# A change to a kernel

A Trainium2 kernel in Tile. Each change is traced through the code before it is run; then its result is given, and at the end why.

## The inputs

From the reference program:

~~~python
D_MODEL = 1024
BATCH = 1
SEQ = 2048
DEPTH = 2
DEC_BATCH = 1
DEC_SEQ = 512
PAST_LEN = 128
N_EVEN = (DEPTH + 1) // 2
N_ODD = DEPTH // 2
A_HEAD_DIM = 128
A_W = D_MODEL // 2
A_HEADS = A_W // A_HEAD_DIM
B_KEY_DIM = 64
B_VAL_DIM = 128
B_HEADS = (D_MODEL // 2) // B_VAL_DIM
B_K_W = B_HEADS * B_KEY_DIM
B_V_W = B_HEADS * B_VAL_DIM
GK_RANK = 16
GLA_GATE_NORM = 16.0
C_HEAD_DIM = 64
C_W = D_MODEL // 2
C_HEADS = C_W // C_HEAD_DIM
C_KV_HEADS = C_HEADS // 4
C_GROUP = C_HEADS // C_KV_HEADS
C_KV_W = C_KV_HEADS * C_HEAD_DIM
WINDOW = 128
ATT_BLOCK = 128
ROPE_THETA = 10000.0
D_HEAD_DIM = 64
D_W = D_MODEL // 2
D_HEADS = D_W // D_HEAD_DIM
W_RANK = 32
A_RANK = 32
RWKV_LN_EPS = 64e-5
CHUNK = 64
ALPHA = (2 * DEPTH) ** 0.25
BETA = (8 * DEPTH) ** -0.25
EV_SIZES = (A_W, A_W, A_W, A_W, A_W, B_K_W, B_K_W, B_V_W, GK_RANK, GK_RANK, B_V_W)
EV_IN = sum(EV_SIZES)
D_SIZES = (D_W, D_W, D_W, W_RANK, W_RANK, A_RANK, D_W)
D_SLAB = sum(D_SIZES)
OD_IN = sum(OD_SIZES)
~~~

The reference program's inputs, by name, type and shape:

~~~text
x_prompt: float32 [1, 2048, 1024]
x_sample: float32 [1, 512, 1024]
c_prompt: float32 [1, 1024]
c_sample: float32 [1, 1024]
ev_w_mod: float32 [1, 1024, 3072]
ev_b_mod: float32 [1, 3072]
ev_w_in: float32 [1, 1024, 4128]
hgrn_lb_logits: float32 [2, 2, 512]
hgrn_norm: float32 [1, 512]
gla_w_gk: float32 [1, 2, 16, 256]
gla_b_gk: float32 [1, 2, 256]
gla_norm: float32 [1, 512]
ev_w_out: float32 [1, 1024, 1024]
ev_ln_g: float32 [1, 1024]
ev_ln_b: float32 [1, 1024]
od_w_mod: float32 [1, 1024, 3072]
od_b_mod: float32 [1, 3072]
od_w_in: float32 [1, 1024, 3424]
swa_sink: float32 [1, 8]
rwkv_mix: float32 [1, 2, 2144]
rwkv_w0: float32 [1, 2, 512]
rwkv_w_w2: float32 [1, 2, 32, 512]
rwkv_a0: float32 [1, 512]
rwkv_a_w2: float32 [1, 32, 512]
rwkv_k_k: float32 [1, 512]
rwkv_k_a: float32 [1, 512]
rwkv_r_k: float32 [1, 512]
rwkv_ln_w: float32 [1, 512]
rwkv_ln_b: float32 [1, 512]
od_w_out: float32 [1, 1024, 1024]
od_ln_g: float32 [1, 1024]
od_ln_b: float32 [1, 1024]
~~~

## The kernel

This version passes the check below. Parts that the changes do not touch are left out, as marked.

~~~python
import math
from contextlib import ExitStack
import numpy as np
import concourse.bass as bass
import concourse.tile as tile
from concourse import mybir
from concourse._compat import with_exitstack
F32 = mybir.dt.float32
F32R = mybir.dt.float32r
I32 = mybir.dt.int32
BF16 = mybir.dt.bfloat16
AF = mybir.ActivationFunctionType
ALU = mybir.AluOpType
PSUM = bass.MemoryType.PSUM
DRAM = bass.MemoryType.DRAM
D = 1024
KT = 8
NB = 512
CH = 128
# ... lines 20 to 32 left out
class Common:
    def __init__(self, ctx, tc, a, seqs):
# ... lines 35 to 39 left out
        for s, (o, n) in enumerate(seqs):
            self.blk_seq += [s] * (n // NB)
        nc = self.nc
        self.const = ctx.enter_context(tc.tile_pool(name="const", bufs=1))
        self.dram = ctx.enter_context(tc.tile_pool(name="dram", bufs=1, space=DRAM))
# ... lines 45 to 48 left out
        self.ident = self.load_const("ident", [128, 128])
        self.ones = self.const.tile([128, 128], F32, name="onesm")
        nc.vector.memset(self.ones, 1.0 / 128.0)
    def add(self, lane, gen):
        self.lanes.setdefault(lane, []).append(gen)
    def tick(self, n=1):
        for _ in range(n):
            for q in list(self.lanes.values()):
                while q:
# ... lines 58 to 62 left out
    def urgent(self, gen, offset):
        while True:
            with self.tc.high_priority(offset):
                try:
                    next(gen)
                except StopIteration:
                    return
            yield
    def drain(self, lane=None):
        while any(self.lanes.get(lane, []) if lane else [x for q in self.lanes.values() for x in q]):
# ... lines 73 to 76 left out
    def pool(self, ctx, name, bufs=1, side=None):
        return ctx.enter_context(self.tc.tile_pool(name=name, bufs=bufs, side=side, reuse_waits="tile"))
# ... lines 79 to 90 left out
    def tt(self, out, a, b, op, eng=None):
        (eng or self.nc.vector).tensor_tensor(out=out, in0=a, in1=b, op=op)
# ... lines 93 to 100 left out
    def mm(self, out, lhsT, rhs, start=True, stop=True):
        self.nc.tensor.matmul(out=out, lhsT=lhsT, rhs=rhs, start=start, stop=stop)
    def tr(self, out, in_):
        n = in_.shape[0]
        self.nc.tensor.transpose(out, in_, self.ident[0:n, 0:n])
# ... lines 106 to 114 left out
    def proj(self, w, h, ticks=1):
        hi, lo, n = w
        hh, hl = h
        ps = self.pp.tile([128, NB], F32, tag="pp", name="pp")
        for k in range(KT):
            if k in (0, 3, 6):
                self.tick(ticks)
            self.mm(ps[0:n], hi[:, k, 0:n], hh[:, k], start=(k == 0), stop=False)
            self.mm(ps[0:n], hi[:, k, 0:n], hl[:, k], start=False, stop=False)
            self.mm(ps[0:n], lo[:, k, 0:n], hh[:, k], start=False, stop=(k == KT - 1))
        return ps
    def mod_init(self):
        nc, a = self.nc, self.a
        S = len(self.seqs)
        c = self.const.tile([128, KT, S], F32, name="cT")
        nc.sync.dma_start(out=c, in_=a["cT"])
        self.cs = self.const.tile([128, KT, S], F32, name="cS")
        self.act(self.cs, c, AF.Sigmoid)
        self.tt(self.cs, c, self.cs, ALU.mult)
        self.mod = [self.const.tile([128, 24, S], F32, name=f"mod{l}") for l in range(2)]
        self.bmT = [self.load_const(f"bmodT{l}", [128, 24]) for l in range(2)]
    def mod_tiles(self, l, w, t0, nt):
        S = len(self.seqs)
        ps = self.pt.tile([128, nt, S], F32, tag="t", name="mps")
        for t in range(nt):
            for k in range(KT):
                self.mm(ps[:, t], w[:, k, t * 128:t * 128 + 128], self.cs[:, k], start=(k == 0), stop=(k == KT - 1))
        self.tt(self.mod[l][:, t0:t0 + nt], ps, self.bmT[l][:, t0:t0 + nt].unsqueeze(2).to_broadcast([128, nt, S]), ALU.add)
# ... lines 143 to 168 left out
    def gate_rows(self, l, pool):
# ... lines 170 to 172 left out
        for s in range(len(self.seqs)):
            g = pool.tile([128, 1024], F32, name=f"gt{s}")
            for hf in range(2):
                ps = self.psum()
                for j in range(4):
                    k = 4 * hf + j
                    dg = pool.tile([128, 128], F32, tag="dg", bufs=2, name="dg")
                    self.ts(dg, self.ident, self.mod[l][:, 16 + k, s:s + 1], None, ALU.mult)
                    self.mm(ps[:, j * 128:(j + 1) * 128], ones, dg)
                self.act(g[:, hf * NB:(hf + 1) * NB], ps, AF.Identity, bias=1.0)
            out.append(g)
        return out
    def out_proj(self, l, o_scr, x_src, emit_tile):
        tc, nc, a = self.tc, self.nc, self.a
        with ExitStack() as ctx:
# ... lines 188 to 205 left out
            for b in range(self.nblk):
# ... lines 207 to 211 left out
                for t in range(4):
                    tok = b * NB + t * 128
                    sl = slice(t * 128, t * 128 + 128)
# ... lines 215 to 218 left out
                    for hf in range(2):
                        cs = slice(hf * NB, hf * NB + NB)
                        ps = self.pp.tile([128, NB], F32, tag="pp", name="pp")
                        for k in range(KT):
                            if k in (0, 4):
                                self.tick()
                            self.mm(ps, oh[:, k, sl], whi[k][:, cs], start=(k == 0), stop=False)
                            self.mm(ps, oh[:, k, sl], wlo[k][:, cs], start=False, stop=False)
                            self.mm(ps, ol[:, k, sl], whi[k][:, cs], start=False, stop=(k == KT - 1))
                        self.tt(y[:, cs], ps, gt[s][:, cs], ALU.mult)
                        self.stt(y[:, cs], xt[:, cs], ALPHA, y[:, cs], ALU.mult, ALU.add)
                        nc.vector.bn_stats(st[:, hf], y[:, cs])
                    self.add("L", self.ln_tail(b, t, y, st, lng, lnb, emit_tile, (wk, sm)))
            self.drain()
    def ln_tail(self, b, t, y, st, lng, lnb, emit_tile, pools):
# ... lines 234 to 241 left out
        h = slice(0, 512)
        g = slice(512, 1024)
# ... lines 244 to 249 left out
class Even(Common):
# ... lines 251 to 258 left out
    def even_layer(self, mk_emit):
# ... lines 260 to 264 left out
        with ExitStack() as ctx:
# ... lines 266 to 269 left out
            self.rp = self.pool(ctx, "rp")
# ... lines 271 to 336 left out
        return self.wk.tile([128, n], dt, tag=tag, bufs=bufs, name=tag)
    def rt(self, tag):
        return self.rp.tile([128, NB], F32, tag=tag, bufs=5 if tag in ("qb", "dS") else 6, name=tag)
    def decay(self, lf, rows, rev, b, bc, cols, nch0):
# ... lines 341 to 350 left out
        self.tt(bc[rows].rearrange("p (c t) -> p c t", t=CH), b3,
                b3[:, :, mid:mid + 1].to_broadcast([bs.shape[0], 4, CH]), ALU.subtract)
        nc.vector.tensor_copy(cols[rows, nch0:nch0 + 4, 0], b3[:, :, mid])
        nc.vector.tensor_copy(cols[rows, nch0:nch0 + 4, 1], bc[rows].rearrange("p (c t) -> p c t", t=CH)[:, :, end])
    def silu_from(self, ps, out, tag="sg"):
# ... lines 356 to 358 left out
    def att(self, kf, qf, kb, qb):
        nc = self.nc
        at = self.wk.tile([128, 4, 128], F32, tag="at", bufs=1, name="at")
        bA, bB = self.abuf
        H = 64
        pa = self.pt.tile([128, 4, 128], F32, tag="t", name="pa")
        pb = self.pt.tile([128, 4, 64], F32, tag="t", name="pb")
        for c in range(4):
# ... lines 367 to 369 left out
            A, B, W = slice(o, o + H), slice(o + H, o + CH), slice(o, o + CH)
            self.mm(pa[0:H, c], kf[:, A], qf[:, W])
            self.mm(pa[H:CH, c], kb[:, B], qb[:, W])
            self.mm(pb[0:H, c], kb[:, A], qb[:, A])
            self.mm(pb[H:CH, c], kf[:, B], qf[:, B])
        mA = self.mask_a[:].bitcast(I32).unsqueeze(1).to_broadcast([128, 4, 64])
        mB = self.mask_b[:].bitcast(I32).unsqueeze(1).to_broadcast([128, 4, 64])
# ... lines 377 to 379 left out
        nc.scalar.copy(at[0:H, :, H:CH], pa[0:H, :, H:CH])
        nc.scalar.copy(at[H:CH, :, 0:H], pa[H:CH, :, 0:H])
# ... lines 382 to 385 left out
    def tok_major(self, src, tag, eng):
        ps = self.psum()
        for c in range(4):
            self.tr(ps[:, c * CH:(c + 1) * CH], src[:, c * CH:(c + 1) * CH])
        t = self.wt(tag)
        (self.nc.scalar.copy if eng == "a" else self.nc.vector.tensor_copy)(t, ps)
        return t
    def post(self, o, col, b):
# ... lines 394 to 399 left out
        ps = self.psum()
        self.mm(ps, self.ones, sq)
        rs = self.wt("sq2")
        self.act(rs, ps, AF.Ln, bias=self.eps6)
# ... lines 404 to 418 left out
    def hgrn(self, h):
        nc, a = self.nc, self.a
        W = [self.w_tile(a["w0"], h * 640 + 128 * j, 128) for j in range(5)]
        nch = self.T // CH
        cols = [self.sm.tile([128, nch, 2], F32, tag=f"cl{d}", name=f"cl{d}") for d in range(2)]
        every = slice(0, 128)
        for s, (o0, n) in enumerate(self.seqs):
            live, state = {}, {"z": None, "done": False}
            b0, b1 = o0 // NB, (o0 + n) // NB
            for b in range(b0, b1):
# ... lines 429 to 431 left out
                E, K, Q = {}, {}, {}
# ... lines 433 to 450 left out
                nc.scalar.copy(vT, ps)
# ... lines 452 to 454 left out
                for d in range(2):
                    Q[d] = self.wt("q0", bufs=2) if d == 0 else qb
                    self.stt(Q[d], q, self.nol[:, d, h:h + 1], E[d], ALU.mult, ALU.mult)
# ... lines 458 to 461 left out
                self.add("P", self.hgrn_block(h, b, c0, K, Q, vT, oT, dSb, cols, state, b == b1 - 1))
            self.add("B", self.hgrn_back(h, b0, b1, live, cols, state))
    def hgrn_block(self, h, b, c0, K, Q, vT, oT, dSb, cols, state, last):
# ... lines 465 to 471 left out
        at = yield from self.att(K[0], Q[0], K[1], Q[1])
        for d in range(2):
            p = self.psum()
            for c in range(4):
                sl = slice(c * CH, c * CH + CH)
                self.mm(p[:, sl], kt[d][:, sl], vtok[:, sl])
            if d == 0:
                dsf = self.wt("dsf")
                nc.scalar.copy(dsf, p)
            else:
                nc.scalar.copy(dSb, p)
            yield
        po = self.po.tile([128, NB], F32, tag="o", name="po")
        for c in range(4):
            sl = slice(c * CH, c * CH + CH)
# ... lines 487 to 496 left out
            self.mm(po[:, sl], vtok[:, sl], at[:, c], start=True, stop=z is None)
            if z is not None:
                self.mm(po[:, sl], st, Q[0][:, sl], start=False, stop=True)
            state["z"] = zn
            yield
        nc.scalar.copy(oT, po)
# ... lines 503 to 505 left out
    def hgrn_back(self, h, b0, b1, live, cols, state):
        nc = self.nc
        while not state["done"]:
            yield
        z = None
        for b in reversed(range(b0, b1)):
# ... lines 512 to 514 left out
            for c in reversed(range(4)):
                cc = b * 4 + c
                sl = slice(c * CH, c * CH + CH)
                em, eg = cols[1][:, cc, 0:1], cols[1][:, cc, 1:2]
                zn = self.wk.tile([128, 128], F32, tag="zb", bufs=2, name="zb")
                if z is not None:
# ... lines 521 to 525 left out
                    self.mm(po[:, sl], st, qb[:, sl])
# ... lines 527 to 529 left out
            w = slice(0, 3 * CH) if lastb else slice(0, NB)
# ... lines 531 to 533 left out
    def gla(self, h):
# ... lines 535 to 538 left out
        W = [self.w_tile(a["w0"], base + 128 * j, 128) for j in range(3)]
        nch = self.T // CH
        cols = self.sm.tile([128, nch, 2], F32, tag="cl0", name="cl0")
        HF = (slice(0, 64), slice(64, 128))
        for s, (o0, n) in enumerate(self.seqs):
            live, state = {}, {"done": False}
            b0, b1 = o0 // NB, (o0 + n) // NB
            for b in range(b0, b1):
# ... lines 547 to 550 left out
                if h == 0:
# ... lines 552 to 554 left out
                    nc.scalar.copy(zl[64:96], zl[0:32])
# ... lines 556 to 560 left out
                nc.scalar.copy(vT, ps)
                pz = self.psum()
                self.mm(pz, self.gw[:, h * 128:h * 128 + 128], zl)
# ... lines 564 to 590 left out
    def gla_block(self, h, k, q, vT, oT, dS, state, last):
# ... lines 592 to 596 left out
        at = yield from self.att(k[0:64], q[0:64], k[64:128], q[64:128])
        p = self.psum()
        for c in range(4):
            sl = slice(c * CH, c * CH + CH)
            self.mm(p[:, sl], kt[:, sl], vtok[:, sl])
        nc.scalar.copy(dS, p)
        yield
        po = self.po.tile([128, NB], F32, tag="o", name="po")
        for c in range(4):
            sl = slice(c * CH, c * CH + CH)
            self.mm(po[:, sl], vtok[:, sl], at[:, c])
        nc.scalar.copy(oT, po)
        if last:
            state["done"] = True
        yield
    def gla_back(self, h, b0, b1, live, cols, state):
        nc = self.nc
        HF = (slice(0, 64), slice(64, 128))
        while not state["done"]:
            yield
        z = [None, None]
        for i in range(4 * (b1 - b0)):
            for d in range(2):
                rows = HF[d]
                c = 4 * b0 + i if d == 0 else 4 * b1 - 1 - i
                zn = self.wk.tile([128, 128], F32, tag=f"zg{d}", bufs=2, name="zg")
                dS = live[c // 4][2].rearrange("p (c v) -> p c v", v=CH)[rows, c % 4]
                em, eg = cols[rows, c, 0:1], cols[rows, c, 1:2]
                if z[d] is None:
                    self.ts(zn[rows], dS, eg, None, ALU.mult)
                    nc.vector.memset(dS, 0.0)
                else:
                    self.stt(zn[rows], z[d][rows], em, dS, ALU.mult, ALU.add)
                    self.ts(zn[rows], zn[rows], eg, None, ALU.mult)
                    self.act(dS, z[d][rows], AF.Copy, scale=em)
                z[d] = zn
            if i % 2:
                yield
        for b in range(b0, b1):
            oT, qd, dS = live[b]
            po = self.po.tile([128, NB], F32, tag="o", name="po")
            for c in range(4):
                sl = slice(c * CH, c * CH + CH)
                self.mm(po[:, sl], dS[:, sl], qd[:, sl])
            self.tt(oT, po, oT, ALU.add)
            yield from self.post(oT, 4 + h, b)
def odd_cols():
    out = []
    for g in range(2):
        out += list(range(256 * g, 256 * g + 256))
        out += list(range(512 + 64 * g, 512 + 64 * g + 64))
        out += list(range(640 + 64 * g, 640 + 64 * g + 64))
        out += list(range(768 + 256 * g, 768 + 256 * g + 256))
    base = 1280
    sw = list(range(64, 128)) + list(range(0, 64))
    for p in range(4):
        for off, perm in ((0, None), (512, None), (1024, sw), (1632, sw)):
            o = base + off + 128 * p
            out += [o + j for j in (perm or range(128))]
    out += list(range(base + 1536, base + 1632))
    return np.array(out)
RC = 64
# ... lines 659 to 664 stand in the diff
        nc = self.nc
        self.x1_scr = self.dram.tile([self.T, 1024], F32, name="x1_scr")
        self.h1_scr = self.dram.tile([self.nblk, 2, 128, KT, NB], F32, name="h1_scr")
        def emit(b, t, y, pools):
            wk, sm = pools
            s = self.blk_seq[b]
            tok = b * NB + t * 128
            nc.sync.dma_start(out=self.x1_scr[tok:tok + 128, :], in_=y)
            h = wk.tile([128, KT, 128], F32, tag="h1", bufs=1, name="h1")
            hh = wk.tile([128, KT, 128], F32R, tag="h1h", bufs=1, name="h1h")
            hl = wk.tile([128, KT, 128], F32R, tag="h1l", bufs=1, name="h1l")
            for hf in range(2):
                ps = self.psum()
                for j in range(4):
                    k = hf * 4 + j
                    self.tr(ps[:, j * 128:(j + 1) * 128], y[:, k * 128:(k + 1) * 128])
                for j in range(4):
                    k = hf * 4 + j
                    sc, sh = self.mod[1][:, 8 + k, s:s + 1], self.mod[1][:, k, s:s + 1]
                    if hf == 0:
                        self.act(h[:, k], ps[:, j * 128:(j + 1) * 128], AF.Identity, bias=sh, scale=sc)
                    else:
                        self.ts(h[:, k], ps[:, j * 128:(j + 1) * 128], sc, sh, ALU.mult, ALU.add)
                yield
            self.act(hh, h, AF.Copy)
            self.tt(hl, h, hh, ALU.subtract, nc.gpsimd)
            ts = slice(t * 128, t * 128 + 128)
            nc.sync.dma_start(out=self.h1_scr[b, 0, :, :, ts], in_=hh[:].bitcast(F32))
            nc.sync.dma_start(out=self.h1_scr[b, 1, :, :, ts], in_=hl[:].bitcast(F32))
            yield
        return emit
    def get_h1(self, b):
        hh = self.hp.tile([128, KT, NB], F32R, tag="hh", name="hh")
        hl = self.hp.tile([128, KT, NB], F32R, tag="hl", name="hl")
        self.nc.sync.dma_start(out=hh[:].bitcast(F32), in_=self.h1_scr[b, 0])
        self.nc.sync.dma_start(out=hl[:].bitcast(F32), in_=self.h1_scr[b, 1])
        return hh, hl
    def rwkv_consts(self):
        nc, a = self.nc, self.a
        self.mixv = self.load_const("mix", [128, 17, 2])
        self.mixc = self.const.tile([128, 17], F32, name="mixc")
        self.tt(self.mixc, self.mixv[:, :, 0], self.mixv[:, :, 1], ALU.add)
        self.ts(self.mixc, self.mixc, -1.0, 1.0, ALU.mult, ALU.add)
        self.rv = self.load_const("rvec", [128, 8, 4])
        self.omka = self.const.tile([128, 4], F32, name="omka")
        self.ts(self.omka, self.rv[:, 4], -1.0, 1.0, ALU.mult, ALU.add)
        self.bones = self.load_const("bones", [128, 128])
        self.swones = self.load_const("swones", [128, 128])
        self.tiny = self.cst("k8ln2", 8.0 * math.log(2.0))
        self.eps64 = self.cst("eps64", 64e-5)
        nb = self.nblk
        self.z_scr = self.dram.tile([4, 2, nb, 128, 8, 256], F32, name="z_scr")
        self.v_scr = self.dram.tile([4, 2, nb, 64, 8, 128], F32, name="v_scr")
        self.g_scr = self.dram.tile([4, nb, 128, NB], F32, name="g_scr")
        self.bv_scr = self.dram.tile([4, nb, 128, NB], F32, name="bv_scr")
        self.l_scr = self.dram.tile([nb, 3, 96, NB], F32, name="l_scr")
        self.aq_scr = self.dram.tile([2, nb, 128, 4, NB], F32, name="aq_scr")
# ... lines 722 to 730 left out
    def layer1_proj(self):
        tc, nc, a = self.tc, self.nc, self.a
        T = self.T
        with ExitStack() as ctx:
            mkp = lambda n, b: ctx.enter_context(tc.tile_pool(name=n, bufs=b, space=PSUM, reuse_waits="tile"))
# ... lines 736 to 741 left out
            cp = self.pool(ctx, "cp1")
            lw = cp.tile([96, 3, 512], F32R, name="lw_s")
# ... lines 744 to 751 left out
            rst = cp.tile([128, 8, 65], BF16, name="rst65")
# ... lines 753 to 756 left out
            for d in range(2):
                t = cp.tile([128, 8, 65], F32, name=f"sf{d}")
# ... lines 759 to 763 left out
            for p, al in passes:
                rj = [] if p is None else ([4] if p == 0 else []) + [1, 0, 2, 3]
                W = {}
# ... lines 767 to 771 left out
                for s, (o0, n) in enumerate(self.seqs):
                    prev = None
                    for b in range(o0 // NB, (o0 + n) // NB):
                        h = self.get_h1(b)
                        z = {}
                        while self.rows_out > 1:
                            self.tick()
                        for j in rj:
# ... lines 780 to 782 left out
                            nc.scalar.copy(t[0:m, 1:NB + 1], ps[0:m])
# ... lines 784 to 789 left out
                        if prev is not None and rj:
                            self.add("R", self.rwkv_rows(p, *prev))
                            self.rows_out += 1
                        prev = (b, z)
                        for g, j in al:
                            while len(self.lanes.get("R", [])) > 3:
# ... lines 796 to 799 left out
                            nc.scalar.copy(x, ps)
                            self.add("R", self.attn_rows(g, b, j, x))
                    if rj:
                        for j, t in prev[1].items():
                            nc.gpsimd.memset(t[:, NB + 1:NB + 2], 0.0)
                        self.add("R", self.rwkv_rows(p, *prev))
                        self.rows_out += 1
            self.drain()
    def attn_rows(self, g, b, j, x):
# ... lines 809 to 819 left out
        sw = self.tmp()
        for r in range(0, m, 32):
            o = r + 32 if r % 64 == 0 else r - 32
            nc.sync.dma_start(out=sw[o:o + 32], in_=x[r:r + 32])
# ... lines 824 to 827 left out
        if j == 2:
            vp = self.psum()
            for c in range(4):
                self.tr(vp[:, c * 128:(c + 1) * 128], x[:, c * 128:(c + 1) * 128])
            vt = self.tmp()
            v4 = vt[:, 0:256].rearrange("p (c j) -> p c j", j=64)
            nc.scalar.copy(v4, vp.rearrange("p (c j) -> p c j", j=128)[:, :, 64:128])
# ... lines 835 to 839 left out
        self.tt(sw[0:m], sw[0:m], sin[0:m], ALU.mult)
        yield
        self.tt(xc[0:m], xc[0:m], sw[0:m], ALU.add)
# ... lines 843 to 847 left out
        for i, t in enumerate((hi, lo)):
# ... lines 849 to 865 left out
        return self.wk.tile([128, n], dt, tag=tag, bufs=bufs, name=tag)
    def tmp(self):
        return self.wk.tile([128, NB], F32, tag="tmp", bufs=TMP1, name="tmp")
    def rwkv_rows(self, p, b, z):
# ... lines 870 to 872 left out
        H0, H1 = slice(0, 64), slice(64, 128)
        if p == 0:
# ... lines 875 to 883 left out
            for j in range(3):
                r = slice(32 * j, 32 * j + 32)
# ... lines 886 to 896 left out
        ps = self.psum()
        self.mm(ps, self.bones, sq)
# ... lines 899 to 904 left out
        for j in range(3):
# ... lines 906 to 908 left out
            self.mm(ps, self.lw[:, j, p * 128:p * 128 + 128], t)
# ... lines 910 to 927 left out
        nc.scalar.copy(X2[H0], km[H0])
        nc.scalar.copy(X1[H1], km[H1])
# ... lines 930 to 934 left out
        ps = self.psum()
        self.mm(ps, self.swones, t)
# ... lines 937 to 942 left out
        for d in range(2):
            db = b if d == 0 else fb
            view = (lambda t: c64(t)) if d == 0 else (lambda t: c64(t)[:, ::-1, ::-1])
            G = self.wk.tile([128, 8, 65], F32, tag="G", bufs=1, name="G")
            fl = lambda t: t[:].rearrange("p c t -> p (c t)")
            nc.vector.tensor_tensor_scan(fl(G), fl(self.rst65), fl(self.sfb[d]), 0.0, ALU.mult, ALU.add)
            e1 = self.wk.tile([128, 8, 65], F32, tag="e1", bufs=1, name="e1")
            self.act(e1, G, AF.Exp, scale=-DEC)
            e2 = self.wk.tile([128, 8, 64], F32, tag="e2", bufs=1, name="e2")
            self.act(e2, G[:, :, 1:65], AF.Exp, scale=DEC)
            vv = v
            if d == 1:
                vv = self.tmp()
                nc.scalar.copy(vv, v[:, ::-1])
            yield
            nc.vector.tensor_copy(self.ecol[:, p, d, db * 8:db * 8 + 8], e1[:, :, 64])
            Z = self.wk.tile([128, 8, 256], F32, tag="Z", bufs=1, name="Z")
            self.tt(Z[:, :, 0:64], view(kk), e1[:, :, 0:64], ALU.mult)
            self.tt(Z[:, :, 64:128], view(r), e1[:, :, 1:65], ALU.mult, nc.gpsimd)
            self.tt(Z[:, :, 128:192], view(X1), e2, ALU.mult)
            self.tt(Z[:, :, 192:256], view(X2), e2, ALU.mult)
            nc.sync.dma_start(out=self.z_scr[p, d, db], in_=Z)
            yield
            vp = self.psum()
            for c in range(4):
                self.tr(vp[:, c * 128:(c + 1) * 128], vv[:, c * 128:(c + 1) * 128])
            vt = self.tmp()
            nc.scalar.copy(vt, vp)
            v4 = vt.rearrange("p (c j) -> p c j", j=128)
            for o in range(2):
                nc.sync.dma_start(out=self.v_scr[p, d, db, :, o::2], in_=v4[64 * o:64 * o + 64])
            yield
        self.rows_out -= 1
    def layer1_core(self):
        tc, nc, a = self.tc, self.nc, self.a
        with ExitStack() as ctx:
            cp = self.pool(ctx, "cp2")
            lp = self.pool(ctx, "lp2")
            self.wk = self.pool(ctx, "wk2", bufs=2)
            self.ap = self.pool(ctx, "ap2", bufs=2)
            mkp = lambda n, b: ctx.enter_context(tc.tile_pool(name=n, bufs=b, space=PSUM, reuse_waits="tile"))
            pg, pr, pT, pc = mkp("pg", 1), mkp("pr", 1), mkp("pT", 2), mkp("pc", 1)
            self.pa = mkp("pa", 2)
            self.pt = pr
            mk = cp.tile([128, 2, 64], F32, name="mk")
            nc.sync.dma_start(out=mk, in_=a["mk"])
            mS = mk[:, 0:1].to_broadcast([128, 4, 64])
            mI = mk[:, 1:2].to_broadcast([128, 4, 64])
            mb = cp.tile([128, 4, 16], F32, name="mkb")
            nc.sync.dma_start(out=mb, in_=a["mkb"])
            M0, M1, MO = (mb[:, i:i + 1].to_broadcast([128, 8, 16]) for i in range(3))
            ME = [mb[:, 3:4, i:i + 1].to_broadcast([128, 8, 16]) for i in range(2)]
            Q = (slice(0, 64), slice(64, 128))
            B1, B2 = (slice(0, 32), slice(64, 96)), (slice(32, 64), slice(96, 128))
            NS = 4
            every = slice(0, 128)
            def zeroed(name, shape, eng):
                t = cp.tile(shape, F32, name=name)
                eng.memset(t, 0.0)
# ... lines 1002 to 1017 stand in the diff
                    for i in range(n // NB):
# ... lines 1019 to 1107 stand in the diff
                nc.sync.dma_start(out=TC, in_=tms[n % 2][d].rearrange("c p t -> p c t"))
                yield
                small = lambda tag: lp.tile([128, 8, 32], F32, tag=tag, bufs=2, name=tag)
                te, tt, xs = small("TE"), small("TT"), small("XS")
                for i in range(2):
                    self.tt(te[:, :, 16 * i:16 * i + 16], TC, ME[i], ALU.mult)
                nc.vector.transpose(out=tt, in_=te)
                x = pT.tile([128, 8, 32], F32, tag="t", name="px")
                for c in range(8):
                    for g in range(4):
                        q = slice(32 * g, 32 * g + 32)
                        self.mm(x[q, c], LO[q, c], tt[q, c])
                nc.scalar.copy(xs, x)
                yield
                y = pT.tile([128, 8, 32], F32, tag="t", name="py")
                for c in range(8):
                    for g in range(4):
                        q = slice(32 * g, 32 * g + 32)
                        self.mm(y[q, c], xs[q, c], te[q, c])
                self.tt(te, te, y, ALU.add)
# ... lines 1128 to 1134 stand in the diff
                    for i in range(2):
                        self.mm(x[B2[i], c], OF[B1[i], c], tt[B1[i], c])
                xs = small("XS")
                nc.scalar.copy(xs[B2[0]], x[B2[0]])
                nc.vector.tensor_copy(xs[B2[1]], x[B2[1]])
                yield
                y = pT.tile([128, 8, 32], F32, tag="t", name="py")
                for c in range(8):
                    for i in range(2):
                        self.mm(y[B1[i], c], xs[B2[i], c], te[B2[i], c])
                nc.scalar.copy(tl[B1[0], :, B2[0]], y[B1[0]])
                nc.vector.tensor_copy(tl[B1[1], :, B2[1]], y[B1[1]])
                yield
                for hf in range(2):
                    GB, R, rho, sw = data.pop((n, d, hf))
                    t1 = pT.tile([128, 4, 128], F32, tag="t", name="t1")
                    for c in range(4):
                        self.mm(t1[:, c], tl[:, 4 * hf + c], R[:, c])
# ... lines 1153 to 1158 stand in the diff
                        q, o = Q[hd], Q[1 - hd]
                        f = pT.tile([128, 4, 128], F32, tag="t", name="fin")
                        for c in range(4):
                            self.mm(f[:, c], sw[hd][:, c], GB[hd][:, c])
                        self.tt(RX[q, :, 0:64], f[q, :, 0:64], rho[q], ALU.add)
                        self.tt(RX[q, :, 64:128], f[q, :, 64:128],
# ... lines 1165 to 1171 stand in the diff
            rx = {}
            S0 = [None, None]
            ns = [0, 0]
            acc = set()
            acc_scr = self.dram.tile([2, self.nblk, 128, NB], F32, name="acc_scr")
            def chain(n, d):
                p, b, first = steps[n]
                if first:
                    S0[d] = None
                od = self.wk.tile([128, NB], F32, tag=f"od{d}", bufs=1, name="od")
                o4 = od.rearrange("p (c t) -> p c t", t=RC)
                if d == 1:
                    o4 = o4[:, ::-1, ::-1]
                for hf in range(2):
                    while (n, d, hf) not in rx:
                        yield
                    RX, OH = rx.pop((n, d, hf))
                    for c in range(4):
                        k = c % 2
                        if k == 0:
                            po = pc.tile([128, 4, 64], F32, tag=f"c{d}", name="chain")
                            skips = 0
                        ss = SS[d][ns[d] % 2]
                        ns[d] += 1
                        skip = S0[d] is None
                        if not skip:
                            self.mm(po[:, k:3:2 - k], S0[d], RX[:, c].rearrange("p (a b) -> p a b", b=64))
                            self.tt(ss[Q[1], Q[0]], po[Q[1], 2], OH[Q[1], c, 64:128], ALU.add)
                            self.tt(ss[Q[0], Q[1]], po[Q[0], 2], OH[Q[0], c, 64:128], ALU.add)
                        else:
                            nc.vector.tensor_copy(ss[Q[1], Q[0]], OH[Q[1], c, 64:128])
# ... lines 1203 to 1209 stand in the diff
                        gc = b * 8 + 4 * hf + c
                        self.act(s0, tp, AF.Copy, scale=self.ecol[:, p, d, gc:gc + 1])
                        S0[d] = s0
                        yield
# ... lines 1214 to 1219 stand in the diff
                    while len(self.lanes.get("post", [])) > 1:
                        yield
                    o1 = self.wk.tile([128, NB], F32, tag="oacc", bufs=2, name="oacc")
                    nc.sync.dma_start(out=o1, in_=acc_scr[p % 2, nb_])
                    yield
                    yield
                    self.tt(o1, od, o1, ALU.add, nc.gpsimd)
                    self.add("post", self.rwkv_post(p, nb_, o1))
                else:
                    nc.sync.dma_start(out=acc_scr[p % 2, nb_], in_=od)
                    acc.add((p, nb_))
                yield
            self.add("X", self.attention())
            for n in range(N):
# ... lines 1234 to 1241 stand in the diff
        t1 = lambda: self.wk.tile([128, NB], F32, tag="ptmp", bufs=3, name="ptmp")
        ps = self.psum()
        self.mm(ps, self.bmean, o)
        c = t1()
        self.tt(c, o, ps, ALU.subtract)
        sq = t1()
        self.act(sq, c, AF.Square)
        yield
        ps = self.psum()
        self.mm(ps, self.bmean, sq)
        self.act(sq, ps, AF.Ln, bias=self.eps64)
        self.act(sq, sq, AF.Exp, scale=-0.5)
        g = t1()
        nc.sync.dma_start(out=g, in_=self.bv_scr[p, b])
        yield
        yield
        self.tt(c, c, sq, ALU.mult)
        self.ts(c, c, self.rv[:, 6, p:p + 1], self.rv[:, 7, p:p + 1], ALU.mult, ALU.add)
        yield
        self.tt(c, c, g, ALU.add, nc.gpsimd)
        g = t1()
        nc.sync.dma_start(out=g, in_=self.g_scr[p, b])
        yield
        self.tt(c, c, g, ALU.mult, nc.gpsimd)
        yield
        self.out_split(c, 4 + p, b)
        yield
    def attention(self):
        nc, a, ap = self.nc, self.a, self.ap
        msk = ap.tile([128, 384], F32, tag="amask", bufs=1, name="amask")
        nc.sync.dma_start(out=msk, in_=a["amask"])
        snk = ap.tile([128, 8], F32, tag="sink", bufs=1, name="sink")
        nc.sync.dma_start(out=snk, in_=a["sink"])
        nsk = ap.tile([128, 8], F32, tag="nsink", bufs=1, name="nsink")
        self.ts(nsk, snk, -1.0, None, ALU.mult)
        u = 0
        for g in range(2):
            for s, (o0, n) in enumerate(self.seqs):
                for b in range(o0 // NB, (o0 + n) // NB):
                    while self.stepA < 2 * u:
                        yield
                    u += 1
                    yield from self.attend(g, b, o0, o0 + n, msk, snk, nsk)
    def attend(self, g, b, s0, s1, msk, snk, nsk):
        nc, ap = self.nc, self.ap
        w0, w1 = max(b * NB - 128, s0), min(b * NB + NB + 128, s1)
        K = ap.tile([128, 2, 768], F32R, tag="kw", bufs=1, name="kw")
        nc.sync.dma_start(out=K[:, :, 0:w1 - w0].bitcast(F32), in_=self.ak_scr[g, :, :, w0:w1])
        V = ap.tile([128, 6, 64], F32, tag="vw", bufs=1, name="vw")
        nc.sync.dma_start(out=V[:, 0:(w1 - w0) // 128], in_=self.av_scr[g, :, w0 // 128:w1 // 128])
        yield
        for qt in range(4):
            t = b * NB + qt * 128
            k0, k1 = max(t - 128, s0), min(t + 256, s1)
            m0, nk, nt = k0 - (t - 128), k1 - k0, (k1 - k0) // 128
            ts = slice(qt * 128, qt * 128 + 128)
# ... lines 1298 to 1303 left out
            P = []
            yield
            for hd in range(4):
                ps = self.pa.tile([128, 384], F32, tag="s", name="score")
                for i in range(2):
                    self.mm(ps[:, 0:nk], q[:, hd], K[:, i, k0 - w0:k1 - w0], start=(i == 0), stop=(i == 1))
                sp = ap.tile([128, 384], F32, tag="sp", name="sp")
                h = 4 * g + hd
                nc.vector.tensor_tensor_reduce(sp[:, 0:nk], ps[:, 0:nk], msk[:, m0:m0 + nk], -0.125,
                                               nsk[:, h:h + 1], ALU.add, ALU.min, nm[:, hd:hd + 1])
                pr = ap.tile([128, 384], F32, tag="pr", bufs=5, name="pr")
                nc.scalar.activation(out=pr[:, 0:nk], in_=sp[:, 0:nk], func=AF.Exp, bias=nm[:, hd:hd + 1],
                                     scale=-1.0, accum_out=den[:, hd:hd + 1])
                P.append(pr)
                if hd % 2:
# ... lines 1319 to 1326 left out
            for hd in range(4):
                pr = P[hd]
                self.ts(pr[:, 0:nk], pr[:, 0:nk], rd[:, hd:hd + 1], None, ALU.mult)
                pt = self.pa.tile([128, 384], F32, tag="s", name="pt")
                for i in range(nt):
                    self.tr(pt[:, i * 128:(i + 1) * 128], pr[:, i * 128:(i + 1) * 128])
                pT = ap.tile([128, 384], F32, tag="pT", name="pT")
                nc.scalar.copy(pT[:, 0:nk], pt[:, 0:nk])
                yield
                r = slice(64 * (hd % 2), 64 * (hd % 2) + 64)
                for i in range(nt):
                    self.mm(po[r, hd // 2], V[:, (k0 - w0) // 128 + i], pT[:, i * 128:(i + 1) * 128],
# ... lines 1339 to 1345 left out
            for i, t in enumerate((yh, yl)):
# ... lines 1347 to 1362 left out
def prep(inputs, tp=2048, ts=512):
# ... lines 1364 to 1366 left out
    x = np.concatenate([g["x_prompt"][0][:tp], g["x_sample"][0][:ts]], 0)
# ... lines 1368 to 1371 left out
    r["ident"] = np.eye(128, dtype=np.float32)
# ... lines 1373 to 1399 left out
    sw = np.concatenate([np.arange(64, 128), np.arange(64)])
    pr = lambda v: v.reshape(4, 128).T
    ps = lambda v: v.reshape(4, 128)[:, sw].T
    r["rvec"] = f(np.stack([pr(g["rwkv_w0"][0][0]), pr(g["rwkv_w0"][0][1]), pr(g["rwkv_a0"][0]), pr(g["rwkv_k_k"][0]),
                            pr(g["rwkv_k_a"][0]), pr(g["rwkv_r_k"][0]), ps(g["rwkv_ln_w"][0]),
# ... lines 1405 to 1407 left out
    hd = np.arange(128) // 64
    r["bones"] = f((hd[:, None] == hd[None]).astype(np.float32))
    r["swones"] = f((hd[:, None] != hd[None]).astype(np.float32))
# ... lines 1411 to 1424 left out
    wo = g["od_w_out"][0].copy()
    rows = np.arange(1024)
    for p in range(4):
        o = 512 + 128 * p
        rows[o:o + 128] = o + sw
# ... lines 1430 to 1445 left out
~~~

## The check

Each version is built for the chip and then run in the instruction-level simulator with its race detector on. The run must end, and the outputs must be finite and agree with the reference within bounds. A version can fail by a data race, a semaphore race, a deadlock, NaN or inf, wrong values, a read of memory that it has not written, or a refusal by the build. The simulator fills memory that was never written with NaN and refuses most reads of bytes that still belong to an earlier tile. Tile gives a tile its slot at its first write; tiles of one tag take their slots in the order in which the code first writes them, while other ready work may be reordered; a deadlock over slots is found when the kernel is built. The race detector takes semaphore waits and drains, with what follows from them, as order. Queue order serves between TensorE's matmuls and transposes, except in the row-tile case below; on another engine it does not order a compute instruction's write after an earlier compute instruction's read, whatever the distance. It also counts as data races, when nothing orders them, two engines on one PSUM bank and 32-partition quadrant, reads included; two matmuls from different row tiles of one tiling mode into one bank and quadrant; and two Pool instructions in which different Q7 cores both read or both write the same 16 partitions, the cores being counted from each operand's start partition. A wait on an engine's compute instruction covers its earlier compute instructions. Most reads of SBUF or PSUM bytes last written under another tensor's name are refused, padding included.

## Change 1, to the kernel above

~~~diff
--- before.py
+++ after.py
@@ -659,6 +659,7 @@
 TMP1 = 8
 COSB = 1
 PRI = (1000, 3000, 2000)
+INVP = False
 DEC = math.exp(-0.5)
 class Odd(Even):
     def odd_emit(self):
@@ -1002,16 +1003,10 @@
                 return t
             TL = [zeroed(f"TL{d}", [128, 8, 128], nc.vector) for d in range(2)]
             SS = [[zeroed(f"SS{d}{i}", [128, 128], nc.vector) for i in range(2)] for d in range(2)]
-            SW = [[[cp.tile([128, 4, 128], F32, name=f"SW{d}{i}{h}") for h in range(2)] for i in range(NS)] for d in range(2)]
-            def unit_rows(sw):
-                for h in range(2):
-                    nc.gpsimd.tensor_copy(sw[h][Q[h]], self.ident[Q[h]].unsqueeze(1).to_broadcast([64, 4, 128]))
-            for i in range(NS):
-                for d in range(2):
-                    for h in range(2):
-                        o = Q[1 - h]
-                        (nc.vector, nc.gpsimd)[h].memset(SW[d][i][h][o, :, Q[h]], 0.0)
-                        nc.scalar.copy(SW[d][i][h][Q[h]], self.ident[Q[h]].unsqueeze(1).to_broadcast([64, 4, 128]))
+            MVP = [zeroed(f"MV{d}", [128, 4, 128], nc.gpsimd) for d in range(2)]
+            SW = [[[zeroed(f"SW{d}{i}{h}", [128, 4, 128], (nc.vector, nc.gpsimd)[h]) for h in range(2)]
+                   for d in range(2)] for i in range(NS)]
+            SW = [[SW[i][d] for i in range(NS)] for d in range(2)]
             steps = []
             for p in range(4):
                 for s, (o0, n) in enumerate(self.seqs):
@@ -1019,89 +1014,90 @@
                         steps.append((p, o0 // NB + i, i == 0))
             N = len(steps)
             data = {}
-            doneA, doneI = [False] * N, [False] * N
-            nT = [0, 0]
+            doneA, doneI = set(), set()
+            INV = nc.gpsimd if INVP else nc.vector
+            nT, nC = [0, 0], [0, 0]
             self.stepA = 0
             lms = [self.dram.tile([2, 8, 128, 16], F32, name=f"lm{i}") for i in range(2)]
             tms = [self.dram.tile([2, 8, 128, 16], F32, name=f"tm{i}") for i in range(2)]
-            def stageA(n):
+            def stageA(n, d):
                 p, b, _ = steps[n]
                 self.stepA = n
-                for d in range(2):
-                    LD = lp.tile([128, 8, 32], F32, tag="LD", bufs=2, name="LD")
-                    OF = lp.tile([128, 8, 32], F32, tag=f"OF{d}", bufs=2, name="OF")
-                    LO = lp.tile([128, 8, 32], F32, tag=f"LO{d}", bufs=2, name="LO")
-                    data[n, d] = (OF, LO)
-                    for hf in range(2):
-                        u = 2 * n + hf
-                        while nT[d] < u - NS + 1:
-                            yield
-                        cs = slice(4 * hf, 4 * hf + 4)
-                        sw = SW[d][u % NS]
-                        GB = [lp.tile([128, 4, 128], F32, tag=f"GB{d}{hd}", bufs=4, name="GB") for hd in range(2)]
-                        R = lp.tile([128, 4, 128], F32, tag=f"R{d}", bufs=4, name="R")
-                        rho = lp.tile([128, 4, 64], F32, tag=f"rho{d}", bufs=4, name="rho")
-                        data[n, d, hf] = (GB, R, rho, sw)
-                        Z = lp.tile([128, 4, 256], F32, tag="Z", bufs=2, name="Zc")
-                        nc.sync.dma_start(out=Z, in_=self.z_scr[p, d, b, :, cs])
-                        nc.sync.dma_start(out=rho, in_=self.z_scr[p, d, b, :, cs, 64:128])
-                        LR = lp.tile([128, 4, 128], F32, tag="LR", bufs=2, name="LR")
-                        for hd in range(2):
-                            o = Q[1 - hd]
-                            nc.sync.dma_start(out=LR[Q[hd], :, Q[hd]], in_=self.z_scr[p, d, b, Q[hd], cs, 0:64])
-                            nc.sync.dma_start(out=sw[hd][o, :, o], in_=self.v_scr[p, d, b, :, cs, o])
+                LD = lp.tile([128, 8, 32], F32, tag="LD", bufs=2, name="LD")
+                OF = lp.tile([128, 8, 32], F32, tag=f"OF{d}", bufs=2, name="OF")
+                LO = lp.tile([128, 8, 32], F32, tag=f"LO{d}", bufs=2, name="LO")
+                data[n, d] = (OF, LO)
+                for hf in range(2):
+                    u = 2 * n + hf
+                    while nT[d] < u - NS + 1:
+                        yield
+                    cs = slice(4 * hf, 4 * hf + 4)
+                    sw = SW[d][u % NS]
+                    GB = [lp.tile([128, 4, 128], F32, tag=f"GB{d}{hd}", bufs=4, name="GB") for hd in range(2)]
+                    R = lp.tile([128, 4, 128], F32, tag=f"R{d}", bufs=4, name="R")
+                    rho = lp.tile([128, 4, 64], F32, tag=f"rho{d}", bufs=4, name="rho")
+                    data[n, d, hf] = (GB, R, rho, sw)
+                    Z = lp.tile([128, 4, 256], F32, tag="Z", bufs=2, name="Zc")
+                    nc.sync.dma_start(out=Z, in_=self.z_scr[p, d, b, :, cs])
+                    nc.sync.dma_start(out=rho, in_=self.z_scr[p, d, b, :, cs, 64:128])
+                    MV = MVP[d]
+                    for hd in range(2):
+                        o = Q[1 - hd]
+                        nc.sync.dma_start(out=sw[hd][o, :, o], in_=self.v_scr[p, d, b, :, cs, o])
+                    for hd in range(2):
+                        q, o = Q[hd], Q[1 - hd]
+                        ps = pg.tile([128, 4, 128], F32, tag="g", name="gram")
+                        for c in range(4):
+                            self.mm(ps[:, c], Z[q, c, 128:256], Z[q, c, 0:128])
+                        for i, blk in enumerate((B1[hd], B2[hd])):
+                            nc.scalar.copy(LD[blk, cs], ps[blk, :, 32 * i:32 * i + 32])
+                        nc.scalar.copy(OF[B1[hd], cs], ps[B1[hd], :, 32:64])
+                        self.tt(GB[hd][:, :, 0:64], ps[:, :, 64:128], mI, ALU.mult)
+                        self.tt(MV[o, :, q], ps[o, :, 0:64], mS[o], ALU.mult)
+                        yield
+                    bk = pr.tile([128, 4, 128], F32, tag="t", name="bk")
+                    for c in range(4):
+                        self.tr(bk[:, c], Z[:, c, 128:256])
+                    for hd in range(2):
+                        nc.scalar.copy(GB[hd][:, :, 64:128], bk[:, :, Q[hd]])
+                    yield
+                    rp = pr.tile([128, 4, 128], F32, tag="t", name="rps")
+                    for c in range(4):
                         for hd in range(2):
                             q, o = Q[hd], Q[1 - hd]
-                            ps = pg.tile([128, 4, 128], F32, tag="g", name="gram")
-                            for c in range(4):
-                                self.mm(ps[:, c], Z[q, c, 128:256], Z[q, c, 0:128])
-                            for i, blk in enumerate((B1[hd], B2[hd])):
-                                nc.scalar.copy(LD[blk, cs], ps[blk, :, 32 * i:32 * i + 32])
-                            nc.scalar.copy(OF[B1[hd], cs], ps[B1[hd], :, 32:64])
-                            self.tt(GB[hd][:, :, 0:64], ps[:, :, 64:128], mI, ALU.mult)
-                            self.tt(LR[o, :, q], ps[o, :, 0:64], mS[o], ALU.mult)
-                            yield
-                        bk = pr.tile([128, 4, 128], F32, tag="t", name="bk")
-                        for c in range(4):
-                            self.tr(bk[:, c], Z[:, c, 128:256])
-                        for hd in range(2):
-                            nc.scalar.copy(GB[hd][:, :, 64:128], bk[:, :, Q[hd]])
-                        yield
-                        rp = pr.tile([128, 4, 128], F32, tag="t", name="rps")
-                        for c in range(4):
-                            for hd in range(2):
-                                self.mm(rp[Q[hd], c], LR[:, c, Q[hd]], sw[hd][:, c])
-                        nc.scalar.copy(R, rp)
-                        yield
-                    LC = lp.tile([128, 8, 16], F32, tag="LC", bufs=2, name="LC")
-                    L1 = lp.tile([128, 8, 16], F32, tag="L1", bufs=1, name="L1")
-                    self.tt(LC, LD[:, :, 0:16], M0, ALU.mult)
-                    self.tt(L1, LD[:, :, 16:32], M1, ALU.mult)
-                    self.tt(LC, LC, L1, ALU.add)
-                    nc.sync.dma_start(out=lms[n % 2][d].rearrange("c p t -> p c t"), in_=LC)
-                    nc.vector.memset(LO[:, :, 0:16], 0.0)
-                    self.tt(LO[:, :, 16:32], LD[:, :, 16:32], MO, ALU.mult)
-                doneA[n] = True
-            def inverse(n):
-                while not doneA[n]:
+                            self.mm(rp[q, c, q], Z[:, c, 0:64], self.ident[:, q])
+                            self.mm(rp[q, c, o], MV[:, c, q], sw[hd][:, c, o])
+                    nc.scalar.copy(R, rp)
                     yield
-                A = self.wk.tile([128, 16, 16], F32, tag="A", bufs=2, name="A")
-                nc.sync.dma_start(out=A, in_=lms[n % 2].rearrange("d c (g s) t -> (d c g) s t", s=16))
+                LC = lp.tile([128, 8, 16], F32, tag="LC", bufs=2, name="LC")
+                L1 = lp.tile([128, 8, 16], F32, tag="L1", bufs=1, name="L1")
+                self.tt(LC, LD[:, :, 0:16], M0, ALU.mult)
+                self.tt(L1, LD[:, :, 16:32], M1, ALU.mult)
+                self.tt(LC, LC, L1, ALU.add)
+                nc.sync.dma_start(out=lms[n % 2][d].rearrange("c p t -> p c t"), in_=LC)
+                nc.vector.memset(LO[:, :, 0:16], 0.0)
+                self.tt(LO[:, :, 16:32], LD[:, :, 16:32], MO, ALU.mult)
+                doneA.add((n, d))
+            def inverse(n, d):
+                while (n, d) not in doneA:
+                    yield
+                A = self.wk.tile([64, 16, 16], F32, tag=f"A{d}", bufs=2, name="A")
+                nc.sync.dma_start(out=A, in_=lms[n % 2][d].rearrange("c (g s) t -> (c g) s t", s=16))
                 yield
-                tp = self.wk.tile([128, 64], F32, tag="tp", bufs=1, name="tp")
+                tp = self.wk.tile([64, 64], F32, tag=f"tp{d}", bufs=1, name="tp")
                 for j in range(14, 0, -1):
                     w = 15 - j
                     t3 = tp[:, 0:j * w].rearrange("p (a b) -> p a b", b=w)
-                    self.tt(t3, A[:, 0:j, j:j + 1].to_broadcast([128, j, w]),
-                            A[:, j:j + 1, j + 1:16].to_broadcast([128, j, w]), ALU.mult)
-                    self.tt(A[:, 0:j, j + 1:16], A[:, 0:j, j + 1:16], t3, ALU.add)
+                    self.tt(t3, A[:, 0:j, j:j + 1].to_broadcast([64, j, w]),
+                            A[:, j:j + 1, j + 1:16].to_broadcast([64, j, w]), ALU.mult, INV)
+                    self.tt(A[:, 0:j, j + 1:16], A[:, 0:j, j + 1:16], t3, ALU.add, INV)
                     if j % 5 == 0:
                         yield
-                nc.vector.memset(A[:].rearrange("p a b -> p (a b)")[:, 0:256:17], 1.0)
-                nc.sync.dma_start(out=tms[n % 2].rearrange("d c (g s) t -> (d c g) s t", s=16), in_=A)
-                doneI[n] = True
+                INV.memset(A[:].rearrange("p a b -> p (a b)")[:, 0:256:17], 1.0)
+                nc.sync.dma_start(out=tms[n % 2][d].rearrange("c (g s) t -> (c g) s t", s=16), in_=A)
+                doneI.add((n, d))
             def stageT(n, d):
-                while not doneI[n]:
+                while (n, d) not in doneI:
                     yield
                 tl, (OF, LO) = TL[d], data.pop((n, d))
                 TC = lp.tile([128, 8, 16], F32, tag="TC", bufs=2, name="TC")
@@ -1128,7 +1124,7 @@
                 for i in range(2):
                     nc.vector.transpose(out=tt[B1[i]], in_=te[B1[i]])
                     nc.scalar.copy(tl[B2[i], :, B2[i]], te[B2[i]])
-                    nc.gpsimd.tensor_copy(tl[B1[i], :, B1[i]], te[B1[i]])
+                    nc.vector.tensor_copy(tl[B1[i], :, B1[i]], te[B1[i]])
                 yield
                 x = pT.tile([128, 8, 32], F32, tag="t", name="px")
                 for c in range(8):
@@ -1153,6 +1149,8 @@
                     nc.scalar.copy(sw[0][Q[0]], t1[Q[0]])
                     nc.scalar.copy(sw[1][Q[1]], t1[Q[1]])
                     yield
+                    while nC[d] < nT[d] - 1:
+                        yield
                     RX = self.wk.tile([128, 4, 128], F32, tag=f"RX{d}", bufs=2, name="RX")
                     OH = self.wk.tile([128, 4, 128], F32, tag=f"OH{d}", bufs=2, name="OH")
                     for hd in range(2):
@@ -1165,7 +1163,6 @@
                                 self.ident[q, q].unsqueeze(1).to_broadcast([64, 4, 64]), ALU.add)
                         nc.scalar.copy(OH[o], f[o])
                         if hd == 1:
-                            unit_rows(sw)
                             rx[n, d, hf] = (RX, OH)
                             nT[d] += 1
                         yield
@@ -1203,7 +1200,6 @@
                             nc.vector.tensor_copy(ss[Q[0], Q[1]], OH[Q[0], c, 64:128])
                             nc.vector.tensor_copy(o4[:, 0], OH[:, 0, 0:64])
                             skips = 1
-                        yield
                         tp = po[:, 2:4].rearrange("p a b -> p (a b)")
                         self.tr(tp, ss)
                         s0 = self.wk.tile([128, 128], F32, tag=f"S0{d}", bufs=2, name="S0")
@@ -1214,6 +1210,7 @@
                         if k == 1:
                             self.tt(o4[:, 4 * hf + c - 1 + skips:4 * hf + c + 1], po[:, skips:2],
                                     OH[:, c - 1 + skips:c + 1, 0:64], ALU.add)
+                    nC[d] += 1
                 nb_ = b if d == 0 else self.flip(b)
                 if (p, nb_) in acc:
                     acc.remove((p, nb_))
@@ -1234,8 +1231,8 @@
                 for d in range(2):
                     self.add(f"T{d}", self.urgent(stageT(n, d), PRI[0]))
                     self.add(f"C{d}", self.urgent(chain(n, d), PRI[1]))
-                self.add("A", stageA(n))
-                self.add("I", self.urgent(inverse(n), PRI[2]))
+                    self.add(f"A{d}", stageA(n, d))
+                    self.add(f"I{d}", self.urgent(inverse(n, d), PRI[2]))
             self.drain()
     def rwkv_post(self, p, b, o):
         nc = self.nc
~~~

### Trace

1. Hunks in order.
- `INVP = False`: `INV` becomes `nc.vector`.
- Setup: `SW` tiles are zeroed whole, the identity fill and `unit_rows` go. New `MVP[d]`, [128,4,128], zeroed on GpSimd.
- `stageA(n, d)`: one lane per direction. `LR` and its DMA go, `MV[o, :, q]` is written, and `rp` (pool `pr`, tag "t", one slot) gets two matmuls per `c, hd`.
- `inverse(n, d)`: `A{d}` [64,16,16], `tp{d}` [64,64], DMA on `lms[n % 2][d]` and `tms[n % 2][d]`.
- `stageT`: one copy into `tl` moves from GpSimd to VectorE, a wait on `nC` stands before `RX`/`OH`, the `unit_rows(sw)` call goes.
- `chain`: one `yield` removed, `nC[d] += 1` per half.
- Lanes `A{d}` and `I{d}` replace "A" and "I".

2. `SW` contents. For head h, `sw[h][o, :, o]` is loaded by DMA in `stageA`, `sw[h][o, :, Q[h]]` stays zero from `zeroed`, and `sw[h][Q[h]]` is zero at first and later holds `t1[Q[h]]` from `stageT`. Every byte is written under its own name before any read. The index swap `SW[i][d]` gives the old `SW[d][i]` layout. The final matmul `f[:, c] = sw[hd][:, c].T @ GB[hd][:, c]` reads after the `t1` copy, as before.

3. Does the stale `t1` in `sw[hd][q]` corrupt `rp[q, c, o]`? The line is `self.mm(rp[q, c, o], MV[:, c, q], sw[hd][:, c, o])`. `MV[o, :, q]` is written for each head; `MV[q, :, q]` is never written after the zeroing. So rows q of `sw` are multiplied by zero, and stale `t1` is finite. The result is `MV[o,c,q].T @ V`, which equals the old value, where the identity rows `ident[q]` are zero in columns o. At u = 4 the slot 0 is reused after `nT[d] >= 1`, and the values hold.

4. The other new matmul: `self.mm(rp[q, c, q], Z[:, c, 0:64], self.ident[:, q])`. The stationary operand is [128, 64], the moving one [128, 64], the output [64, 64]. For hd = 0, q = 0:64: out[m, n] = sum over k of Z[k, c, m] * ident[k, n] = Z[n, c, m] for n in 0..63. For hd = 1, `ident[:, 64:128]` selects k = 64 + n, giving Z[64+n, c, m] on partitions 64..127. The old code gave `LR[q, c, q].T @ ident[q, q]`, with `LR[q, :, q]` loaded from `z_scr[.., Q[hd], cs, 0:64]`: the same numbers.

5. PSUM bits in `rp`. The tile is 4 x 128 x 4 = 2048 bytes, one bank. All sixteen matmuls have `start=True, stop=True`. The Trainium skill's page "PSUM — Partial Sum Buffer" states that a first matmul clears the written-bits of the bank on its quadrants and leaves the data. Nothing accumulates here, so each [64,64] block survives. Blocks (q,q) and (q,o) for both heads and c = 0..3 cover the whole bank before `nc.scalar.copy(R, rp)`.

6. Row tiles in `rp`. Both new matmuls contract over partitions 0..127, so they share one row tile, and the outputs start at 0 or 64, as in the old `rp[Q[hd], c]`. Queue order between TensorE instructions serves. The gram matmuls from row tiles 0 and 64 go to separate `ps` tiles of the one-slot tag "g", each waiting for the release by the readers of the one before.

7. Two lanes on shared tags. A tick visits A0 then A1. Tag "g": each `ps` is written and fully read inside one segment with no `yield` between, so the slot is released without help from the other lane. The same holds for `bk` and for `rp` in tag "t". Tag "Z", two slots: A0 holds one from its DMA to the `rp` matmuls, A1 the other; the next `Z` of A0 is created after its own last reader was traced. Tag "LD", two slots: one per lane, and `LD` of step n+1 is first written after the `LC`/`LO` lines of step n. `LC` and `L1` live inside one segment. A lane that waits on `nT[d]` holds an `LD` but only one, so at most two are live.

8. `MV` reuse. `MVP[d]` is private to lane d. The write for half u+1 is traced after the `rp` matmuls of half u, and Tile orders that write after those reads on the same tile.

9. `inverse` shapes. `lms[..][d]` is [8,128,16]; "c (g s) t -> (c g) s t" with s = 16 gives g = 8, 64 partitions, matching `A`. The c step is 2048 elements and g steps 256 eight times, so the merge is uniform. The largest j*w is 7*8 = 56, under 64. All operands start at partition 0. The diagonal memset `0:256:17` names 16 elements.

10. DRAM double buffers. Could `stageA(n+2, d)` overwrite `lms[n % 2][d]` before `inverse(n, d)` is traced? Its half 1 has u = 2n+5 and needs `nT[d] >= 2n+2`, so `stageT(n, d)` is finished, and that came after `doneI` held (n, d). `inverse(n+2, d)` writes `tms` only after `doneA` holds (n+2, d), past the `TC` load of step n. `OF{d}`/`LO{d}` of step n+2 are first written at u = 2n+4, needing `nT >= 2n+1`, after their readers in `stageT(n)`.

11. The `nC` wait. Half 0: 0 < -1 false. Half 1: 0 < 0 false. Half 2: `nT` = 2 waits for `nC` = 1. `chain` raises it after consuming half 0, which needs only `rx[0, d, 0]`, already set. The deferred add under `if k == 1` reads `OH` before `nC[d] += 1`, so the slot's readers are all traced. At the last step n = 19, half 39 needs `nC >= 38`, reached once chain 18 has done both halves. `chain` also waits on lane "post", which does not depend on `stageT`. No cycle arises.

12. Removed `yield` in `chain`: `self.tr(tp, ss)` overwrites `po[:, 2:4]` after the adds that read `po[.., 2]`; trace order inside the generator is unchanged, and `ss` carries the dependency. `self.stepA` reaches N-1 = 19; attention's last need is 2*9 = 18.

13. Engine move. `nc.vector.tensor_copy(tl[B1[i], :, B1[i]], te[B1[i]])` has one SBUF input, starting at 0 or 64, legal on VectorE. New GpSimd work is full-partition memsets on separate tiles.

14. SBUF per partition. Added: `MV` 4096, `A` from 2048 to 4096, `tp` plus 256, total 6400. Removed: `LR` 4096. Net growth 2304 bytes. The other pools' sizes are in lines left out, so the total cannot be formed.

15. Weighing. Values match the old formulation, every new read has a writer, and slot counts cover two live lanes. The riskiest new access is the read of stale `sw[hd][q, :, o]` in the `rp` matmul, closed by `zeroed(f"MV{d}", ...)` together with the write to `MV[o, :, q]` only. Remaining risk is the 2304 bytes of space and a slot deadlock from the new interleaving with `self.psum()` users of pool `pr`. The version is expected to pass.

Verdict before the run: it passes the check (chance of passing: 71 in 100).

### Result

The version passed the check.

## Why change 1 passed

A near version failed with a data race:

~~~text
PsumBankConflict: PSUM bank conflict (core 0): PE WRITE(rps_21519) and the earlier PE WRITE(rps_21519) both use PSUM bank 1, partitions 0-31, and nothing orders them: the earlier instruction is PE instruction #10765 and engine PE is only synchronized with PE instructions through #10760. PSUM collision: two Tensor Engine matmuls from different row tiles (stationary operands at SBUF partitions 0 and 64, tiling mode 64x64) write the same PSUM bank quadrant (partitions 0-63 and 0-63) without ordering. The PE array runs different row tiles of one tiling mode concurrently; on trn2 this is NRT error 1004 (PSUM_COLLISION) at 4 or more fp32 columns per matmul and silently wrong sums at 1-2 columns.
[cut]
~~~

From that version to this one:

~~~diff
--- before.py
+++ after.py
@@ -1004,10 +1004,8 @@
             TL = [zeroed(f"TL{d}", [128, 8, 128], nc.vector) for d in range(2)]
             SS = [[zeroed(f"SS{d}{i}", [128, 128], nc.vector) for i in range(2)] for d in range(2)]
-            SW = [[[cp.tile([128, 4, 128], F32, name=f"SW{d}{i}{h}") for h in range(2)] for i in range(NS)] for d in range(2)]
-            for i in range(NS):
-                for d in range(2):
-                    for h in range(2):
-                        o = Q[1 - h]
-                        (nc.vector, nc.gpsimd)[h].memset(SW[d][i][h][o, :, Q[h]], 0.0)
+            MVP = [zeroed(f"MV{d}", [128, 4, 128], nc.gpsimd) for d in range(2)]
+            SW = [[[zeroed(f"SW{d}{i}{h}", [128, 4, 128], (nc.vector, nc.gpsimd)[h]) for h in range(2)]
+                   for d in range(2)] for i in range(NS)]
+            SW = [[SW[i][d] for i in range(NS)] for d in range(2)]
             steps = []
             for p in range(4):
@@ -1043,5 +1041,5 @@
                     nc.sync.dma_start(out=Z, in_=self.z_scr[p, d, b, :, cs])
                     nc.sync.dma_start(out=rho, in_=self.z_scr[p, d, b, :, cs, 64:128])
-                    MV = lp.tile([128, 4, 64], F32, tag="MV", bufs=2, name="MV")
+                    MV = MVP[d]
                     for hd in range(2):
                         o = Q[1 - hd]
@@ -1056,5 +1054,5 @@
                         nc.scalar.copy(OF[B1[hd], cs], ps[B1[hd], :, 32:64])
                         self.tt(GB[hd][:, :, 0:64], ps[:, :, 64:128], mI, ALU.mult)
-                        self.tt(MV[o], ps[o, :, 0:64], mS[o], ALU.mult)
+                        self.tt(MV[o, :, q], ps[o, :, 0:64], mS[o], ALU.mult)
                         yield
                     bk = pr.tile([128, 4, 128], F32, tag="t", name="bk")
@@ -1068,6 +1066,6 @@
                         for hd in range(2):
                             q, o = Q[hd], Q[1 - hd]
-                            self.mm(rp[q, c, q], Z[q, c, 0:64], self.ident[q, q])
-                            self.mm(rp[q, c, o], MV[o, c], sw[hd][o, c, o])
+                            self.mm(rp[q, c, q], Z[:, c, 0:64], self.ident[:, q])
+                            self.mm(rp[q, c, o], MV[:, c, q], sw[hd][:, c, o])
                     nc.scalar.copy(R, rp)
                     yield
~~~

The weakest place is the `rp` loop, where 4 × 2 × 2 = 16 matmuls write one 2048-byte PSUM bank with only TensorE queue order between them. The rule comes from the check and the message: that order does not serve for two matmuls from different row tiles of one tiling mode into one bank and quadrant. The Trainium skill's page "PSUM — Partial Sum Buffer" agrees: error 1004 from four fp32 columns up.

The near version used `Z[q, c, 0:64]` and `MV[o, c]` as 64×64 stationary operands. For `hd = 0` they start at partitions 0 and 64, and both write `rp` partitions 0-63. Only `hd = 0` writes those partitions of `rp`, so these are the two kinds of matmul that the message names: "stationary operands at SBUF partitions 0 and 64, tiling mode 64x64". Their disjoint columns do not help, since the bank is shared.

This version uses `Z[:, c, 0:64]` and `MV[:, c, q]`, both 128 rows from partition 0, so one row tile. The extra rows must add nothing. `self.ident[:, q]` is zero on rows o. `MV[q, :, q]` stays zero, because `MVP` is zeroed and only `MV[o, :, q]` is written. Zeroing `SW` whole gives `sw[hd][:, c, o]` a writer on rows q at first use; without it that read would meet unwritten bytes (not run). The simulator pass settles nothing about the chip.

The trace in hindsight. Step 6 decided it: both `rp` matmuls span partitions 0..127 and share one row tile. Step 15 ranked the stale `sw` read as riskiest, but the near run failed on row tiles; step 3 closes the cost of avoiding that.

Step 10 is false in one place: "`OF{d}`/`LO{d}` of step n+2 are first written at u = 2n+4". `LO` is first written by the memset after the `hf` loop, past u = 2n+5, with `nT >= 2n+2`. The conclusion stands. Step 7's "A lane that waits on `nT[d]` holds an `LD`" is true only at half 1: at half 0 that `LD` is not yet written and has no slot. Its bound of two stands.

Step 7's tick order and step 15's `self.psum()` users rested partly on left-out lines. The pass settles both open doubts: the 2304 added bytes fit, and no slot deadlock arose.

To carry over. When one matmul into a PSUM tile is split into several, check the start partition and height of each stationary operand: different row tiles of one tiling mode must not write the same bank and quadrant unordered, even in disjoint columns. Where operands are widened to 128 rows, check that the extra rows are written and meet zeros.
